# A change to a kernel

A Trainium2 kernel in raw Bass. Each change is traced through the code before it is run; then its result is given, and at the end why.

## The inputs

From the reference program:

~~~python
D_MODEL = 1024
BATCH = 1
SEQ = 256
DEPTH = 2
SSM_GROUP = 16
SSM_GROUPS = 32
SSM_WIDTH = SSM_GROUP * SSM_GROUPS
SSM_STATE = 64
N_HEADS = 8
HEAD_DIM = 64
V_DIM = 2 * HEAD_DIM
QK_WIDTH = N_HEADS * 2 * HEAD_DIM
ATTN_WIDTH = N_HEADS * V_DIM
Q_BLOCK = 128
ROPE_THETA = 10000.0
IN_COLS = SSM_WIDTH + 2 * QK_WIDTH + ATTN_WIDTH + 2 * D_MODEL
SPLITS = [SSM_WIDTH,
          SSM_WIDTH + QK_WIDTH,
          SSM_WIDTH + 2 * QK_WIDTH,
          SSM_WIDTH + 2 * QK_WIDTH + ATTN_WIDTH,
          SSM_WIDTH + 2 * QK_WIDTH + ATTN_WIDTH + D_MODEL]
D_FF = 2816
N_EXPERTS = 8
TOP_K = 2
N_DENSE = (DEPTH + 1) // 2
N_MOE = DEPTH // 2
EPS = 1e-6
SUBLN_EPS = 1e-5
kernel_name = 'hybrid_s5_diffattn_moe_trunk'
~~~

The reference program's inputs, by name, type and shape:

~~~text
x: float32 [1, 256, 1024]
positions: int32 [1, 256]
mix_norm: float32 [2, 1024]
w_in: float32 [2, 1024, 5632]
ssm_lambda_re: float32 [2, 32, 64]
ssm_lambda_im: float32 [2, 32, 64]
ssm_log_dt: float32 [2, 32]
ssm_b_re: float32 [2, 32, 64, 16]
ssm_b_im: float32 [2, 32, 64, 16]
ssm_c_re: float32 [2, 32, 16, 64]
ssm_c_im: float32 [2, 32, 16, 64]
ssm_d: float32 [2, 32, 16]
w_glu: float32 [2, 512, 512]
b_glu: float32 [2, 512]
lambda_q1: float32 [2, 64]
lambda_k1: float32 [2, 64]
lambda_q2: float32 [2, 64]
lambda_k2: float32 [2, 64]
subln: float32 [2, 128]
w_proj_ssm: float32 [2, 512, 1024]
w_proj_attn: float32 [2, 1024, 1024]
w_out: float32 [2, 1024, 1024]
ffn_norm: float32 [2, 1024]
dense_w_gate: float32 [1, 1024, 2816]
dense_w_up: float32 [1, 1024, 2816]
dense_w_down: float32 [1, 2816, 1024]
router_w: float32 [1, 1024, 8]
moe_w_gate: float32 [1, 8, 1024, 2816]
moe_w_up: float32 [1, 8, 1024, 2816]
moe_w_down: float32 [1, 8, 2816, 1024]
final_norm: float32 [1024]
~~~

## The kernel

This version passes the check below. Parts that the changes do not touch are left out, as marked.

~~~python
import math
from contextlib import ExitStack
import numpy as np
import concourse.bass as bass
from concourse import mybir
F32 = mybir.dt.float32
F32R = mybir.dt.float32r
BF16 = mybir.dt.bfloat16
I32 = mybir.dt.int32
U32 = mybir.dt.uint32
ALU = mybir.AluOpType
ACT = mybir.ActivationFunctionType
AX_X = mybir.AxisListType.X
P = 128
SEQ, D, DEPTH = 256, 1024, 2
NT = SEQ // P
KD = D // P
# ... lines 18 to 22 left out
BLK = SEQ // LAGS
# ... lines 24 to 26 left out
FF, EXPERTS = 2816, 8
FB = 256
NJ = FF // FB
# ... lines 30 to 39 left out
SEG = 33
NRAW, NW, AHEAD = 4, 3, 2
# ... lines 42 to 47 left out
PAIR_OF = [0, 1, 0, 1, 0, 1, 0, 0, 0, 3, 0, 3, 0, 3, 1, 0, 3, 1]
# ... lines 49 to 66 left out
FFN_SETUP = {4: ([("bT", 0), ("bT", 1)], [("bT", 2), ("bT", 3)]), 6: ([("tT", 0)], [])}
# ... lines 68 to 71 left out
FFN_SLOTS = [("g", 0), ("u", 0)]
for _j in range(NJ - 1):
    FFN_SLOTS += [("g", _j + 1), ("u", _j + 1), ("d", _j)]
FFN_SLOTS += [("d", NJ - 1)]
FFN_AT = {what: i for i, what in enumerate(FFN_SLOTS)}
NB = 6
ROUND_SLOTS = [(w, 0, h) for w in "gu" for h in range(2)]
ROUND_SLOTS += [("g", 1, 0), ("g", 1, 1), ("u", 1, 0), ("u", 1, 1)]
for _j in range(2, NB - 1):
    ROUND_SLOTS += [("g", _j, 0), ("d", 2 * _j - 4, 0), ("g", _j, 1), ("d", 2 * _j - 3, 0), ("u", _j, 0), ("u", _j, 1)]
ROUND_SLOTS += [("gu", NB - 1, 0), ("gu", NB - 1, 1)] + [("d", _m, 0) for _m in range(2 * NB - 6, NJ)]
ROUND_AT = {what: i for i, what in enumerate(ROUND_SLOTS)}
LAST_UP = [ROUND_AT["u" if j < NB - 1 else "gu", j, 1] for j in range(NB)]
# ... lines 85 to 101 left out
COL_AT = {n: sum(k for _, k, _ in COLUMN_ARRAYS[:i]) for i, (n, _, _) in enumerate(COLUMN_ARRAYS)}
# ... lines 103 to 107 left out
def mixer_mid(l, s):
    todo = list(SETUP_MID.get(s, [])) if l == 0 else []
    if s in (6, 8, 10, 12):
        todo.append(("qkT", (s - 4) // 2))
    if 0 <= s - 15 < HEADS:
        todo.append(("scores", s - 15))
    if 0 <= s - 16 < HEADS:
        todo.append(("wT", s - 16))
    if s == 30:
        todo.append(("mT", 1))
    return todo
def mixer_tail(l, s):
    todo = list(SETUP_TAIL.get(s, [])) if l == 0 else []
    if 0 <= s - 16 < HEADS:
        todo.append(("o", s - 16))
    if 0 <= s - 17 < HEADS:
        todo.append(("oT", s - 17))
    if s in BU_AT:
        todo.append(("bu", BU_AT[s]))
    if s in Y_AT:
        todo.append(("y", Y_AT[s]))
    if s == 27:
        todo.append(("mT", 0))
    return todo
H1_ORDER = (0, 2, 1, 3)
TR = []
for _l in range(DEPTH):
    TR += [(_l, "h1", g) for g in H1_ORDER]
    for _s in range(SEG):
        for _w, _h in mixer_mid(_l, _s) + mixer_tail(_l, _s):
            if _w in ("wT", "o", "oT", "bT", "tT"):
                TR.append((_l, _w, _h))
            if _w in ("qkT", "mT"):
# ... lines 141 to 147 stand in the diff
LAST_TR = ROUND_TR + ["ST0", "ST1"]
def block_width(j):
    return 512 if j < NB - 1 else FF - 512 * (NB - 1)
def trunk(nc, t):
    ctx = ExitStack()
    with ctx:
        here = [(nc.sbuf_base + 63) // 64 * 64]
        def at(name, shape, dt, addr):
# ... lines 156 to 169 left out
        def sem(name):
            return ctx.enter_context(nc.semaphore(name))
        x = sb("x_tok", [P, NT, D])
        a_hT = room(16384)
        hTh = at("hT_hi", [P, KD, SEQ], F32R, a_hT)
        hTl = at("hT_lo", [P, KD, SEQ], F32R, a_hT + 8192)
# ... lines 176 to 228 left out
        qT = at("qT", [P, HEADS, SEQ], F32, a_q)
        kT = at("kT", [P, HEADS, SEQ], F32, a_k)
# ... lines 231 to 237 left out
        ySh = at("yS_hi", [P, CT, SEQ], F32R, a_yh)
        ySl = at("yS_lo", [P, CT, SEQ], F32R, a_yl)
# ... lines 240 to 247 left out
        yBh = at("yB_hi", [P, KD, SEQ], F32R, a_tab + 16384)
        yBl = at("yB_lo", [P, KD, SEQ], F32R, a_tab + 24576)
# ... lines 250 to 260 left out
        glt = at("glu_tanh", [P, CT, SEQ], F32, a_rr)
# ... lines 262 to 269 left out
        act_t = at("act_ff", [P, 2 * SEQ], F32, a_q)
        sg = at("silu_g", [P, 2 * SEQ], F32, a_q + 2048)
        aTh = at("actT_hi", [P, 2, 2, SEQ], F32R, a_u)
        aTl = at("actT_lo", [P, 2, 2, SEQ], F32R, a_yh)
        hsh = at("hsT_hi", [P, KD, P], F32R, a_k)
        hsl = at("hsT_lo", [P, KD, P], F32R, a_k + 4096)
# ... lines 276 to 286 left out
        S = at("select", [P, NT, P], BF16, a_hT + 12288)
        hs_tok = at("round_rows", [P, D], F32, a_att + 2048)
        ST = at("selectT", [P, SEQ], F32R, a_att + 1024)
# ... lines 290 to 296 left out
        rw = rt("router_w", [P, KD, EXPERTS])
        rw2 = rt("router_w_parts", [P, KD, 2 * EXPERTS], F32R)
        rwh, rwl = rw2[:, :, 0:EXPERTS], rw2[:, :, EXPERTS:2 * EXPERTS]
        lgT = rt("logits_by_expert", [P, SEQ])
# ... lines 301 to 370 left out
        PS = ctx.enter_context(nc.psum_tensor("psum", [P, 8, 512], F32))
        def bank(b):
            return PS[:, b, :]
        s_raw = [sem(f"raw_landed{p}") for p in range(NR)]
        s_hi, s_lo, s_used = sem("w_hi_ready"), sem("w_lo_ready"), sem("w_used")
# ... lines 376 to 385 left out
        s_gr, s_xf, s_ft = sem("gain_row_landed"), sem("x_summed"), sem("dense_down_written")
        s_tr, s_thi = sem("tr_written"), sem("tr_hi_taken")
        s_trf = [sem("tr_free_even"), sem("tr_free_odd")]
        s_acc, s_accA, s_accV = sem("acc_written"), sem("acc_taken_act"), sem("acc_taken_dve")
        s_rope = sem("roped")
        s_bu, s_buf, s_rot = sem("bu_written"), sem("bu_taken"), sem("turned_back")
        s_yc, s_yv = sem("y_products"), sem("y_taken")
        s_gsq, s_gin, s_gth, s_yg, s_ygh, s_ygl = (sem("gelu_square"), sem("gelu_inner"), sem("gelu_tanh_ready"),
                                                   sem("gelu_ready"), sem("yS_hi_ready"), sem("yS_lo_ready"))
# ... lines 395 to 401 stand in the diff
        s_lgl = sem("logits_low_ready")
        s_M = sem("choices_ready")
        s_rwh, s_rwl = sem("router_w_hi_ready"), sem("router_w_lo_ready")
        s_S, s_ysh, s_ysl, s_scat, s_scatv = sem("select_ready"), sem("y_hi_ready"), sem("y_lo_ready"), sem("scattered"), sem("scatter_taken")
        s_fin = sem("out_ready")
        s_y0 = sem("y_first_half_written")
        s_yw, s_gadd, s_idx = sem("y_rows_stored"), sem("rows_added"), sem("row_numbers_ready")
        s_g = [sem(f"rows_fetched_{q}") for q in range(NT)]
# ... lines 410 to 415 left out
        TR0 = len(TR)
        USED_MIX, USED_FFN = 15, 2 * NJ - 1
        GU0 = NJ
        THI_H2 = 2 * (4 + HEADS + 4) + 4 + NJ
# ... lines 420 to 424 left out
        def used(seg, i, r=None):
            if seg in (0, 2):
                blk, h, n = slot_block(i)
                if blk >= WO0 and h == n - 1:
                    return s_acc, acc_count(seg // 2, blk, NT - 1)
                if h == n - 1:
                    return s_acc, 2 * (BLOCK_COUNT * (seg // 2) + blk + 1)
                mine = sum(1 for k in range(i + 1) if slot_block(k)[1] != slot_block(k)[2] - 1)
                return s_used, (0 if seg == 0 else USED_MIX + USED_FFN) + mine
            if seg == 1:
                kind, j = FFN_SLOTS[i]
                if kind == "u":
                    return s_gu, j + 1
                if (kind, j) == ("d", NJ - 1):
                    return s_ft, 4
                return s_used, USED_MIX + sum(1 for k in range(i + 1) if FFN_SLOTS[k][0] != "u")
            if i in LAST_UP:
                return s_gu, r * NB + (GU0 + LAST_UP.index(i) + 1)
            mine = sum(1 for k in range(i + 1) if k not in LAST_UP)
            return s_used, r * USED_ROUND + (USED0 + mine)
        def nslot(seg, i, r=None):
            return seg * SEG + i if seg < 3 else r * SEG + (3 * SEG + i)
# ... lines 447 to 450 left out
        def gate_bank(j):
            return 6
        def norm_bank(l, which, g):
            if (l, which) == (0, 0):
                return (4, 6, 5, 7)[g]
            return 4 + TR_AT[l, ("h1", "h2")[which], g] % 2
        def freed(n, r=None):
            if r is None:
                return s_trf[n % 2], n // 2 + 1
            return s_trf[n % 2], r * (R_TR // 2) + (n // 2 + 1)
# ... lines 461 to 473 left out
        def landed(seg, i, r=None):
# ... lines 475 to 480 left out
        def act_split(act, seg, i, r=None, ahead=False):
            s, val = landed(seg, i, r)
            act.wait_ge(s, val + 16 * ROUND_USES[ROUND_POS[i]] if ahead else val)
            if seg == 3 and (r is not PROLOGUE):
                back = before_in(ROUND_POS, i)
                if ahead:
                    s, val = used(3, back + SEG, r)
                elif back >= 0:
                    s, val = used(3, back, r)
                else:
                    s, val = used(3, back + SEG, r)
                    val = val - (NB if s is s_gu else USED_ROUND)
                act.wait_ge(s, val)
            elif seg == 3 or i < NW:
                if seg:
                    act.wait_ge(*used(seg - 1, i - NW + SEG))
            else:
                act.wait_ge(*used(seg, i - NW))
            nc.scalar.activation(split_of(seg, i)[0], raw_of(seg, i), ACT.Copy).then_inc(s_hi, 1)
        def dve_split(dve, seg, i, r=None, ahead=False):
            dve.wait_ge(s_hi, nslot(seg, i + (SEG + 1 if ahead else 1), r))
            h, l_ = split_of(seg, i)
            nc.vector.tensor_tensor(l_, raw_of(seg, i), h.bitcast(F32), ALU.subtract).then_inc(s_lo, 1)
        def split_ahead(split, eng, seg, i):
            if i + AHEAD < SEG:
                split(eng, seg, i + AHEAD)
            elif seg < 2:
                split(eng, seg + 1, i + AHEAD - SEG)
        def parts(seg, i, k):
            return [a.rearrange("p (k n) -> p k n", k=k) for a in split_of(seg, i)]
# ... lines 511 to 528 left out
        def _(sp):
            stream = t["stream"]
            def load(seg, i, src, r=None, ahead=False):
                if seg < 3:
                    before = seg * SEG + before_in(RAW_POS, i)
                    if before >= 0:
                        sp.wait_ge(s_lo, before + 1)
                elif r is PROLOGUE:
                    sp.wait_ge(s_lo, 3 * SEG + before_in(RAW_POS, i) + 1)
                else:
                    sp.wait_ge(s_lo, nslot(3, before_in(ROUND_POS, i) + (SEG + 1 if ahead else 1), r))
# ... lines 540 to 562 left out
            def shift_direct(l):
                sp.wait_ge(s_tmz, l + 1)
                sp.wait_ge(*freed(TR_AT[l, "tT", 0]))
# ... lines 566 to 625 left out
        def start_turns(own, l, V=nc.vector):
# ... lines 627 to 634 left out
        def double_turns(own, n, V=nc.vector, scratch=None):
# ... lines 636 to 802 left out
        def _(act):
# ... lines 804 to 807 left out
            def norm_sum(q, c, ready, dst):
                cs = slice(c * 512, (c + 1) * 512)
                act.wait_ge(*ready)
                nc.scalar.activation(dst[:, cs], x[:, q, cs], ACT.Square, scale=D ** -0.5,
# ... lines 812 to 818 left out
            def norm_hi(l, which, groups=range(4)):
                for g in groups:
                    n = TR_AT[l, ("h1", "h2")[which], g]
                    q, kh = g // 2, g % 2
                    act.wait_ge(s_tr, n + 1)
                    nc.scalar.activation(hTh[:, 4 * kh:4 * kh + 4, q * P:(q + 1) * P],
# ... lines 825 to 834 left out
            def setup_taken(l, w, h):
                n = TR_AT[l, w, h]
                act.wait_ge(s_tr, n + 1)
# ... lines 838 to 842 left out
                i.then_inc(s_trf[n % 2], 1)
            act_split(act, 0, 0)
            for l in range(DEPTH):
# ... lines 846 to 848 left out
                if l == 0:
                    act_split(act, seg, 1)
# ... lines 851 to 854 left out
                for s in range(SEG):
# ... lines 856 to 884 left out
                    if 0 <= s - 18 < HEADS:
                        h = s - 18
                        n = TR_AT[l, "oT", h]
                        act.wait_ge(s_tr, n + 1)
# ... lines 889 to 892 left out
                    if 0 <= s - 17 < HEADS:
                        act.wait_ge(*freed(TR_AT[l, "o", s - 17]))
# ... lines 895 to 898 left out
                    kt = GELU_AT.get(s)
# ... lines 900 to 903 left out
                    if s < SEG - 1:
                        split_ahead(act_split, act, seg, s)
                    if l == 0:
                        for w, h in SETUP_TAIL.get(s - 1, []) + SETUP_MID.get(s, []):
# ... lines 908 to 915 left out
                    if s in (6, 8, 10, 12):
                        b = (s - 4) // 2
                        dst = qT if b < 3 else kT
                        for q in range(NT):
                            n = TR_AT[l, "qkT", 2 * b + q]
                            act.wait_ge(s_tr, n + 1)
                            h0 = ((b - 1) % 2) * 4
                            nc.scalar.activation(dst[:, h0:h0 + 4, q * P:(q + 1) * P],
                                                 bank(4 + n % 2).rearrange("p (h n) -> p h n", h=4), ACT.Copy).then_inc(s_trf[n % 2], 1)
                    if 0 <= s - 15 < HEADS:
                        h = s - 15
                        act.wait_ge(s_nb, HEADS * l + h + 1)
                        if h:
                            act.wait_ge(s_tr, TR_AT[l, "wT", h - 1] + 1)
# ... lines 930 to 940 left out
                    if s in (28, 30):
                        for g in (s - 28, s - 27):
                            n = TR_AT[l, "mT", g]
                            act.wait_ge(s_tr, n + 1)
                            nc.scalar.activation(hTh[:, 2 * g:2 * g + 2, :],
                                                 bank(4 + n % 2).rearrange("p (k n) -> p k n", k=2), ACT.Copy,
                                                 scale=0.5).then_inc(s_thi, 1)
                if l == 1:
                    act.dma_start(rw[:, :, :], t["router_w"].rearrange("(c p) e -> p c e", p=P)).then_inc(s_rw, 16)
                    act_split(act, 3, 0, PROLOGUE)
                    act.wait_ge(s_rw, 16)
                    nc.scalar.activation(rwh, rw[:, :, :], ACT.Copy).then_inc(s_rwh, 1)
                for q, c in ((0, 0), (0, 1), (1, 0)):
# ... lines 954 to 981 stand in the diff
                    split_ahead(act_split, act, 1, SEG - 2)
                    for q, c in ((0, 0), (0, 1), (1, 0)):
                        norm_sum(q, c, (s_xf, 2 * q + c + 1), outsq[q])
                    norm_hi(1, 0, H1_ORDER[:1])
                    norm_sum(1, 1, (s_xf, 4), outsq[1])
                    norm_hi(1, 0, H1_ORDER[1:2])
                    act_split(act, 2, 1)
                    norm_hi(1, 0, H1_ORDER[2:])
            act_split(act, 3, 1, PROLOGUE)
# ... lines 991 to 994 left out
            act_split(act, 3, 2, PROLOGUE)
# ... lines 996 to 1002 left out
            def act_round(r, first, last=False):
                def written(name):
                    n = TR0 + ROUND_TR.index(name)
                    act.wait_ge(s_tr, r * R_TR + (n + 1))
# ... lines 1007 to 1011 left out
                for i in range(SEG):
# ... lines 1013 to 1017 left out
                    if not last or i + RAHEAD < SEG:
                        round_split(act_split, act, i, r)
                    if i in (7, 13, 19, 25):
                        act_hi((i - 7) // 6)
                    if i in LAST_UP:
                        j = LAST_UP.index(i)
                        n = block_width(j)
                        act.wait_ge(s_gu, r * NB + (GU0 + j + 1))
                        act.wait_ge(s_act, r * NB + (GU0 + j))
                        nc.scalar.activation(moe_sg[:, 0:n], bank(2 + 4 * (j % 2))[:, 0:n], ACT.Silu).then_inc(s_sg, 1)
                for c in range(2):
                    if c == 0:
                        act.wait_ge(s_y0, r + 1)
                    else:
                        act.wait_ge(s_used, r * USED_ROUND + (USED0 + USED_ROUND))
# ... lines 1033 to 1042 left out
            for k, (q, c, _) in enumerate(SCATTERS):
# ... lines 1044 to 1050 left out
        def _(dve):
            own = Own(dve, s_dve)
            V = nc.vector
            def times_gain(n, q, c, ready=None):
                cs = slice(c * 512, (c + 1) * 512)
# ... lines 1056 to 1059 left out
                own.do(V.tensor_tensor(xn[:, q, cs], x[:, q, cs], grow[:, cs], ALU.mult))
            def row_scale(n, q):
                dve.wait_ge(s_rstd, NT * n + q + 1)
                own.settle()
                for c in range(2):
                    cs = slice(c * 512, (c + 1) * 512)
                    V.tensor_scalar(xn[:, q, cs], xn[:, q, cs], rstd[:, q:q + 1], None, ALU.mult).then_inc(s_xn, 1)
# ... lines 1067 to 1100 left out
            def constants():
                dve.wait_ge(s_lame, 1)
                dve.wait_ge(s_trig, 3)
                own.do(V.tensor_tensor(nlam[:, :], lame[:, 1], lame[:, 0], ALU.subtract))
# ... lines 1105 to 1165 left out
            def b_powers(l, part):
# ... lines 1167 to 1173 left out
                if part == 0:
# ... lines 1175 to 1177 left out
                    V.tensor_tensor(Bl[l][:, 0], x1, x2, ALU.subtract).then_inc(s_bl, 1)
# ... lines 1179 to 1215 left out
            def lo_of(dst, src, hi, scale, n, last=True):
                i = V.scalar_tensor_tensor(dst, src, scale, hi.bitcast(F32), ALU.mult, ALU.subtract)
                if last:
                    i.then_inc(s_trf[n % 2], 1)
            def norm_lo(l, which, g):
# ... lines 1221 to 1224 left out
                V.tensor_tensor(hTl[at_], bank(norm_bank(l, which, g)).rearrange("p (k n) -> p k n", n=P), hTh[at_].bitcast(F32),
                                ALU.subtract).then_inc(s_trf[n % 2], 1)
            def rope(l, b, q):
                blk = BLOCK_COUNT * l + b
                dve.wait_ge(s_acc, 2 * blk + q + 1)
                if b > 1 and q == 0:
                    dve.wait_ge(s_tr, TR_AT[l, "qkT", 2 * (b - 1) + 1] + 1)
# ... lines 1232 to 1235 left out
                cs, sn, ns = cosT[:, q, :], sinT[:, q, :], nsinT[:, q, :]
# ... lines 1237 to 1248 left out
            def states(l, b):
# ... lines 1250 to 1252 left out
                cs = slice(4 * b, 4 * b + 4)
# ... lines 1254 to 1278 left out
            def out_block(l, b, tiles=range(NT)):
                pair, cs = PAIR_OF[b], slice(block_column(b), block_column(b) + 512)
# ... lines 1281 to 1295 left out
            for q in range(NT):
                dve.wait_ge(s_rstd, q + 1)
                for c in range(2):
                    cs = slice(c * 512, (c + 1) * 512)
                    V.scalar_tensor_tensor(xn[:, q, cs], x[:, q, cs], rstd[:, q:q + 1], bank(6 + c),
                                           ALU.mult, ALU.mult).then_inc(s_xn, 1)
            dve_split(dve, 0, 0)
            for l in range(DEPTH):
# ... lines 1304 to 1308 left out
                if l == 0:
                    dve_split(dve, seg, 1)
                    lambdas()
                B0 = BLOCK_COUNT * l
                for s in range(SEG):
                    kt = GELU_AT.get(s)
                    yb = bank(7)[:, (kt % 2) * 256:(kt % 2 + 1) * 256] if kt is not None else None
                    if 0 <= s - 17 < HEADS:
                        h = s - 17
                        n = TR_AT[l, "o", h]
                        dve.wait_ge(s_tr, n + 1)
                        if h:
                            dve.wait_ge(s_tr, TR_AT[l, "oT", h - 1] + 1)
                        V.tensor_copy(osb[:, :], bank(4 + n % 2)[:, 0:256]).then_inc(s_trf[n % 2], 1)
                    if 0 <= s - 16 < HEADS:
# ... lines 1324 to 1331 left out
                        for q in range(NT):
                            sl = slice(q * P, q * P + (q + 1) * P)
# ... lines 1334 to 1339 left out
                    if 0 <= s - 18 < HEADS:
                        h = s - 18
                        n = TR_AT[l, "oT", h]
# ... lines 1343 to 1347 left out
                    if 0 <= s - 16 < HEADS:
                        h = s - 16
                        n = TR_AT[l, "wT", h]
                        dve.wait_ge(s_tr, n + 1)
                        if h:
                            dve.wait_ge(s_tr, TR_AT[l, "o", h - 1] + 1)
                        V.tensor_copy(wT[:, :], bank(4 + n % 2)[:, 0:384]).then_inc(s_trf[n % 2], 1)
# ... lines 1355 to 1372 left out
                    if s == Z_LANDED_AT:
                        dve.wait_ge(s_ygh, 2 * l + 1)
                        V.scalar_tensor_tensor(by_block(ySl), by_lag(zT), 0.5, by_block(ySh).bitcast(F32),
                                               ALU.mult, ALU.subtract).then_inc(s_ygl, 1)
                    if l == 0 and s < 5:
                        split_ahead(dve_split, dve, seg, s)
# ... lines 1379 to 1392 left out
                    if s == 23:
                        dve.wait_ge(s_ygh, 2 * (l + 1))
                        V.scalar_tensor_tensor(by_block(ySl), by_lag(zT), 0.25, by_block(ySh).bitcast(F32), ALU.mult,
                                               ALU.subtract).then_inc(s_ygl, 1)
                    if s in (28, 30):
                        for g in (s - 28, s - 27):
                            n = TR_AT[l, "mT", g]
                            thi[0] += 1
                            dve.wait_ge(s_thi, thi[0])
                            lo_of(hTl[:, 2 * g:2 * g + 2, :].rearrange("p k n -> p (k n)"), bank(4 + n % 2),
                                  hTh[:, 2 * g:2 * g + 2, :].rearrange("p k n -> p (k n)"), 0.5, n)
                    if s in (25, 26, 27, 29):
                        out_block(l, {25: PS0, 26: PS0 + 1, 27: PA0, 29: PA0 + 1}[s])
                    if s in (27, 29):
                        cs = slice(0, 512) if s == 27 else slice(512, 1024)
                        dve.wait_ge(s_accV, accv[0])
                        for q in range(NT):
                            i = V.tensor_tensor(gs[:, q, cs], gs[:, q, cs], ga[:, q, cs], ALU.add)
                        i.then_inc(s_m, 1)
                    if s < SEG - 1 and (l or s >= 5):
                        split_ahead(dve_split, dve, seg, s)
# ... lines 1414 to 1420 left out
                if l:
                    dve_split(dve, 3, 0, PROLOGUE)
                    dve.wait_ge(s_rwh, 1)
                    V.tensor_tensor(rwl, rw[:, :, :], rwh.bitcast(F32), ALU.subtract).then_inc(s_rwl, 1)
                for c in range(2):
                    times_gain(n, 0, c, summed(0, c))
                if l == 0:
                    row_scale(n, 0)
                times_gain(n, 1, 0, summed(1, 0))
                if l:
                    row_scale(n, 0)
                    times_gain(n, 1, 1, summed(1, 1))
                for g in (0, 1):
                    norm_lo(l, 1, g)
# ... lines 1435 to 1454 stand in the diff
                        if j in (3, 4):
                            c_powers(1, j - 3)
                        if j == 4:
                            start_turns(own, 1)
                            own.settle()
                        if 4 <= j < 10:
# ... lines 1461 to 1469 stand in the diff
                        i = V.tensor_tensor(x[:, q, c * 512:(c + 1) * 512], x[:, q, c * 512:(c + 1) * 512],
                                            bank(2 * q + c), ALU.add)
                        i.then_inc(s_xf, 1)
                        return s_xf, 2 * q + c + 1
                    for c in range(2):
                        times_gain(2, 0, c, dense_sum(0, c))
                    half = dense_sum(1, 0)
                    row_scale(2, 0)
# ... lines 1478 to 1483 left out
                    dve_split(dve, 2, 1)
# ... lines 1485 to 1496 left out
            V.tensor_copy(lgT[0:2 * EXPERTS, :], bank(0)[0:2 * EXPERTS, 0:SEQ]).then_inc(s_lgl, 1)
            n = TR_AT[1, "logits", 0]
            dve.wait_ge(s_tr, n + 1)
# ... lines 1500 to 1502 left out
            V.tensor_tensor(lg[:, :, :], two[:, :, 0, :], lgl[:, :, :], ALU.add).then_inc(s_trf[n % 2], 1)
            dve.wait_ge(*freed(n))
# ... lines 1505 to 1511 left out
            V.tensor_tensor(ex2[:, :], top[:, :, 1], top[:, :, 0], ALU.subtract).then_inc(s_lg, 1)
# ... lines 1513 to 1521 left out
            n = TR_AT[1, "places", 0]
            dve.wait_ge(s_tr, n + 1)
# ... lines 1524 to 1526 left out
            V.tensor_copy(cnt[:, :], bank(4 + n % 2)[:, 16:24]).then_inc(s_trf[n % 2], 1)
# ... lines 1528 to 1530 left out
            dve.wait_ge(*freed(n))
# ... lines 1532 to 1550 left out
            def hs_lo(g):
                V.tensor_tensor(hsl[:, 4 * g:4 * g + 4, :].rearrange("p k n -> p (k n)"), bank(2 + g),
                                hsh[:, 4 * g:4 * g + 4, :].rearrange("p k n -> p (k n)").bitcast(F32),
                                ALU.subtract).then_inc(s_hsf, 1)
            dve_split(dve, 3, 1, PROLOGUE)
# ... lines 1556 to 1558 left out
            dve_split(dve, 3, 2, PROLOGUE)
# ... lines 1560 to 1562 left out
            def scattered():
                dve.wait_ge(s_gadd, 4)
                for k, (q, c, b) in enumerate(SCATTERS):
# ... lines 1566 to 1575 left out
            def dve_round(r, first, last=False):
# ... lines 1577 to 1582 left out
                def act_lo(j):
                    t, n = hi_taken(f"act{j}"), block_width(j)
                    V.tensor_tensor(bTl[:, j % 2, 0:n // P].rearrange("p k n -> p (k n)"), bank(4 + t % 2)[:, 0:n],
                                    bTh[:, j % 2, 0:n // P].rearrange("p k n -> p (k n)").bitcast(F32),
                                    ALU.subtract).then_inc(s_trf[t % 2], 1)
                for i in range(SEG):
# ... lines 1589 to 1594 left out
                    if last and i == SEG - 1:
                        for q in range(NT):
                            n = TR0 + LAST_TR.index(f"ST{q}")
                            dve.wait_ge(s_tr, r * R_TR + (n + 1))
                            V.tensor_copy(ST[:, q * P:(q + 1) * P], bank(4 + n % 2)[:, 0:P]).then_inc(s_trf[n % 2], 1)
# ... lines 1600 to 1604 left out
                    if not last or i + RAHEAD < SEG:
                        round_split(dve_split, dve, i, r)
# ... lines 1607 to 1613 left out
                    if i in LAST_UP[:5] or i == 28:
                        j = LAST_UP.index(i) if i in LAST_UP else 5
                        n = block_width(j)
                        dve.wait_ge(s_sg, r * NB + (GU0 + j + 1))
                        if j == 5:
                            dve.wait_ge(s_tr, r * R_TR + (TR0 + ROUND_TR.index("act4") + 1))
                        ups = bank(3 + 4 * (j % 2)) if j < NB - 1 else bank(2 + 4 * (j % 2))[:, n:2 * n]
                        V.tensor_tensor(moe_act[:, 0:n], moe_sg[:, 0:n], ups[:, 0:n], ALU.mult).then_inc(s_act, 1)
                for c in range(2 if last else 0):
                    dve.wait_ge(s_ysh, r * 2 + (2 + c + 1))
                    V.tensor_tensor(ysl[:, c * 512:(c + 1) * 512], bank(c), ysh[:, c * 512:(c + 1) * 512].bitcast(F32),
                                    ALU.subtract).then_inc(s_ysl, 1)
# ... lines 1626 to 1634 left out
            for c in range(2):
                cs = slice(c * 512, (c + 1) * 512)
                V.tensor_tensor(outt[:, 1, cs], x[:, 1, cs], gfin[:, cs], ALU.mult).then_inc(s_of, 1)
            dve.wait_ge(s_rstd, NT * 4 + 1)
            for c in range(2):
                cs = slice(c * 512, (c + 1) * 512)
                V.scalar_tensor_tensor(outt[:, 0, cs], x[:, 0, cs], rstd[:, 0:1], gfin[:, cs], ALU.mult, ALU.mult).then_inc(s_of, 1)
        @block.tensor
        def _(pe):
            mm = nc.tensor.matmul
            def mm3(out, lh, ll, rh, rl, start, stop):
                mm(out, lh, rh, start=start, stop=False)
                mm(out, ll, rh, start=False, stop=False)
                return mm(out, lh, rl, start=False, stop=stop)
            def tr_bank(n):
                if n >= 2:
                    pe.wait_ge(*freed(n - 2))
                return bank(4 + n % 2)
            def tr_bank_r(r, name):
                n = TR0 + LAST_TR.index(name)
                pe.wait_ge(*freed(n - 2, r))
                return bank(4 + n % 2)
            def transposes(dst, srcs):
                for k, s in enumerate(srcs):
                    i = nc.tensor.transpose(dst[:, k * P:(k + 1) * P], s, ident[:, :])
                i.then_inc(s_tr, 1)
            def idle_products(n, b=7):
                for _ in range(n):
                    mm(bank(b)[:, 0:P], identb[:, :], maskb[:, :], start=True, stop=True)
            def to_T(l, name, n, groups=range(4)):
                for g in groups:
                    q, kh = g // 2, g % 2
                    b = tr_bank(TR_AT[l, name, g]) if n else bank(norm_bank(0, 0, g))
                    pe.wait_ge(s_xn, 4 * n + (g + 1 if n or g % 2 == 0 else 4))
                    transposes(b, [xn[:, q, k * P:(k + 1) * P] for k in range(4 * kh, 4 * kh + 4)])
            def setup(l, w, h):
# ... lines 1671 to 1689 left out
                i.then_inc(s_tr, 1)
            def between(l, todo):
                for what, h in todo:
                    if what == "scores":
                        if h == 0:
                            acc_free(l, 5)
                            pe.wait_ge(*freed(TR_AT[l, "qkT", 9]))
# ... lines 1697 to 1713 left out
                    elif what == "o":
                        b = tr_bank(TR_AT[l, "o", h])
                        pe.wait_ge(*freed(TR_AT[l, "wT", h]))
# ... lines 1717 to 1721 left out
                        mm(b[:, P:2 * P], wT[:, 2 * P:3 * P], vh[1], start=False, stop=True).then_inc(s_tr, 1)
# ... lines 1723 to 1726 left out
                    elif what == "qkT":
                        for q in range(NT):
                            b = tr_bank(TR_AT[l, "qkT", 2 * h + q])
# ... lines 1730 to 1732 left out
                    elif what in ("bT", "tT"):
                        setup(l, what, h)
                    elif what == "bu":
                        if h == 0:
                            pe.wait_ge(s_u4, 16 * 32 * (l + 1))
                            pe.wait_ge(*freed(TR_AT[l, "bT", 2]))
                            pe.wait_ge(*freed(TR_AT[l, "bT", 3]))
                        if h or l:
                            pe.wait_ge(s_buf, QUADS * l + h)
                        for k in range(4):
                            p = 4 * h + k
                            for c in range(2):
                                for g in range(2):
                                    r = slice(64 * g, 64 * g + 64)
# ... lines 1747 to 1749 left out
                    elif what == "y":
# ... lines 1751 to 1756 left out
                        for k in range(4):
                            p = 4 * h + k
                            S = SS[:, h % 2, :, k * BLK:(k + 1) * BLK]
                            for g in range(2):
                                r = slice(64 * g, 64 * g + 64)
# ... lines 1762 to 1766 left out
                    elif what == "mT":
                        pe.wait_ge(s_m, 2 * l + h + 1)
                        for g in (2 * h, 2 * h + 1):
                            transposes(tr_bank(TR_AT[l, "mT", g]),
# ... lines 1771 to 1781 left out
            for l in range(DEPTH):
                seg = 2 * l
                if l == 0:
                    to_T(l, "h1", 0, H1_ORDER)
                else:
                    idle_products(4)
                    to_T(l, "h1", 2, H1_ORDER[:1])
                    idle_products(20)
                for s in range(SEG - 2):
# ... lines 1791 to 1800 left out
                    if blk == U_BLOCK:
                        for g in (h, 2 + h):
                            pe.wait_ge(*freed(TR_AT[l, "h1", g]))
# ... lines 1804 to 1807 left out
                    if blk == PA0:
                        pe.wait_ge(*freed(TR_AT[l, "oT", 3 + 4 * h]))
                    if blk == WO0:
                        pe.wait_ge(*freed(TR_AT[l, "mT", 1]))
                    pe.wait_ge(s_lo, nslot(seg, s) + 1)
                    H, L = parts(seg, s, 4)
                    if blk in (U_BLOCK, GLU):
                        ah, al = (hTh, hTl) if blk == U_BLOCK else (ySh, ySl)
                        for c in range(CT):
# ... lines 1817 to 1821 left out
                            for kk in range(4):
                                k = 4 * h + kk
                                cs = slice(c * P, (c + 1) * P)
                                i = mm3(o, H[:, kk, cs], L[:, kk, cs], ah[:, k, :], al[:, k, :],
# ... lines 1826 to 1828 left out
                            elif h < nh - 1 and c == CT - 1:
                                i.then_inc(s_used, 1)
                    else:
                        ah, al = ((ySh, ySl) if blk in (PS0, PS0 + 1) else (yBh, yBl) if blk in (PA0, PA0 + 1)
                                  else (hTh, hTl))
                        for q in range(NT):
                            if q:
                                if (l, s) == (1, 0):
                                    to_T(l, "h1", 2, H1_ORDER[2:])
# ... lines 1838 to 1841 left out
                            if s == 0:
                                pe.wait_ge(*freed(TR_AT[l, "h1", 2 * q]))
                            for kk in range(4):
                                k = 4 * h + kk
                                if (l, s, q, kk) == (1, 0, 0, 2):
                                    to_T(l, "h1", 2, H1_ORDER[1:2])
                                tk = slice(q * P, (q + 1) * P)
                                i = mm3(o, ah[:, k, tk], al[:, k, tk], H[:, kk, :], L[:, kk, :],
# ... lines 1850 to 1852 left out
                            elif q == NT - 1:
                                i.then_inc(s_used, 1)
                    between(l, mixer_tail(l, s))
                pe.wait_ge(*freed(TR_AT[l, "mT", 3]))
                for q in range(NT):
                    for s in (SEG - 2, SEG - 1):
                        blk, h, _ = slot_block(s)
                        if (l, q, s) == (0, 1, SEG - 1):
                            to_T(l, "h2", 2 * l + 1, [0, 1])
                        pe.wait_ge(s_lo, nslot(seg, s) + 1)
                        H, L = parts(seg, s, 4)
                        for kk in range(4):
                            k = 4 * h + kk
                            tk = slice(q * P, (q + 1) * P)
                            i = mm3(bank(2 * PAIR_OF[blk] + q), hTh[:, k, tk], hTl[:, k, tk], H[:, kk, :], L[:, kk, :],
# ... lines 1868 to 1898 stand in the diff
                            gate_up2(j + 1)
# ... lines 1900 to 1909 stand in the diff
                                            H[:, k, c * 512:(c + 1) * 512], L[:, k, c * 512:(c + 1) * 512],
                                            start=(j == 0 and k == 0), stop=(j == NJ - 1 and k == 1))
                                if j == NJ - 1:
                                    i.then_inc(s_ft, 1)
                        if j < NJ - 1:
                            i.then_inc(s_used, 1)
                        for w, h in FFN_SETUP.get(j, ([], []))[1]:
                            setup(1, w, h)
            pe.wait_ge(s_rwl, 1)
            b = bank(0)
            for h in range(2):
                for k in range(KD):
                    if h == 0 and k % 4 == 0:
                        pe.wait_ge(s_thi, THI_H2 + 3 + k // 4)
                    if h and k % 4 == 0:
                        pe.wait_ge(*freed(TR_AT[1, "h2", 2 + k // 4]))
                    i = mm(b[0:2 * EXPERTS, 0:SEQ], rw2[:, k, :], (hTh, hTl)[h][:, k, :],
                           start=(h == 0 and k == 0), stop=(h == 1 and k == KD - 1))
            i.then_inc(s_lgw, 1)
            b = tr_bank(TR_AT[1, "logits", 0])
# ... lines 1930 to 1933 left out
            i.then_inc(s_tr, 1)
            b = tr_bank(TR_AT[1, "places", 0])
            idle_products(20)
# ... lines 1937 to 1941 left out
            mm(b[:, 16:24], onesb[:, :], Mb[:, 1, :], start=False, stop=True).then_inc(s_tr, 1)
# ... lines 1943 to 1946 left out
            idle_products(12)
# ... lines 1948 to 1958 left out
            def scatter():
                pe.wait_ge(*freed(TR0 + LAST_TR.index("ST1"), last_round))
                pe.wait_ge(*freed(TR0 + LAST_TR.index("ST0"), last_round))
                for c in range(2):
                    cs = slice(c * 512, (c + 1) * 512)
                    two = [(slice(q * P, (q + 1) * P), bank(b)) for q, c_, b in SCATTERS if c_ == c]
                    pe.wait_ge(s_ysh, last_round * 2 + (2 + c + 1))
                    if c:
                        idle_products(10, b=2)
                        pe.wait_ge(s_ysl, 2)
                    for tk, b in two:
                        mm(b, ST[:, tk], ysh[:, cs], start=True, stop=False)
                    if c == 0:
                        pe.wait_ge(s_ysl, 1)
                    for tk, b in two:
                        mm(b, ST[:, tk], ysl[:, cs], start=False, stop=True).then_inc(s_scat, 1)
            def pe_round(r, last=False):
                def up(i):
                    kind, j, h = ROUND_SLOTS[i]
                    n = 512
                    if kind[0] == "g" and h == 0:
                        if j == 0:
                            pe.wait_ge(s_hsf, r * 2 + 1)
                        elif j == 1:
                            pe.wait_ge(s_act, r * NB + GU0)
                        else:
                            pe.wait_ge(s_act, r * NB + (GU0 + j - 1))
                    if (kind, j, h) == ("g", 0, 1):
                        pe.wait_ge(s_hsf, r * 2 + 2)
                    pe.wait_ge(s_lo, nslot(3, i, r) + 1)
                    nk = SLOT // n
                    H, L = parts(3, i, nk)
                    for k in range(nk):
                        m = mm3(bank(2 + 4 * (j % 2) + (kind == "u"))[:, 0:n], hsh[:, nk * h + k, :], hsl[:, nk * h + k, :],
                                H[:, k, :], L[:, k, :], start=(h == 0 and k == 0), stop=(nk * h + k == KD - 1))
                    m.then_inc(s_gu if i in LAST_UP else s_used, 1)
                def turn(j):
                    b = tr_bank_r(r, f"act{j}")
                    pe.wait_ge(s_act, r * NB + (GU0 + j + 1))
                    transposes(b, [moe_act[:, k * P:(k + 1) * P] for k in range(block_width(j) // P)])
                def down(i):
# ... lines 2000 to 2003 left out
                    pe.wait_ge(s_lo, nslot(3, i, r) + 1)
                    pe.wait_ge(*freed(TR0 + ROUND_TR.index(f"act{j}"), r))
                    H, L = parts(3, i, 2)
                    for c in range(2):
                        for k in range(2):
                            kk = 2 * (d % 2) + k
                            m = mm3(bank(c), bTh[:, j % 2, kk, :], bTl[:, j % 2, kk, :], H[:, k, c * 512:(c + 1) * 512],
                                    L[:, k, c * 512:(c + 1) * 512], start=(d == 0 and k == 0),
                                    stop=(d == NJ - 1 and k == 1))
                        if (d, c) == (NJ - 1, 0):
                            m.then_inc(s_y0, 1)
                    m.then_inc(s_used, 1)
                for i in range(SEG):
                    if last and i == SEG - 1:
                        pe.wait_ge(s_S, NT)
                        for q in range(NT):
                            b = tr_bank_r(r, f"ST{q}")
                            mm(b[:, 0:P], S[:, q, :], identb[:, :], start=True, stop=True).then_inc(s_tr, 1)
# ... lines 2022 to 2113 left out
~~~

## The check

Each version is built for the chip and then run in the instruction-level simulator with its race detector on. The run must end, and the outputs must be finite and agree with the reference within bounds. A version can fail by a data race, a semaphore race, a deadlock, NaN or inf, wrong values, a read of memory that it has not written, or a refusal by the build. The simulator fills memory that was never written with NaN and refuses most reads of bytes that still belong to an earlier tile.

## Change 1, to the kernel above

~~~diff
--- before.py
+++ after.py
@@ -141,7 +141,12 @@
                 TR += [(_l, _w, 2 * _h), (_l, _w, 2 * _h + 1)]
     TR += [(_l, "h2", g) for g in range(4)]
     if _l == 0:
-        TR += [(1, _w, _h) for _j in FFN_SETUP for _part in FFN_SETUP[_j] for _w, _h in _part]
+        TR.append((0, "aT", 0))
+        for _j in range(NJ):
+            TR += [(1, _w, _h) for _w, _h in FFN_SETUP.get(_j, ([], []))[0]]
+            if _j < NJ - 1:
+                TR.append((0, "aT", _j + 1))
+            TR += [(1, _w, _h) for _w, _h in FFN_SETUP.get(_j, ([], []))[1]]
     TR += [] if _l == 0 else [(1, "logits", 0), (1, "places", 0)]
 TR_AT = {what: n for n, what in enumerate(TR)}
 ROUND_TR = [f"act{j}" for j in range(NB)]
@@ -395,7 +400,7 @@
         s_sc, s_nb, s_ex, s_w = sem("scores_written"), sem("exp_bias_ready"), sem("exp_ready"), sem("attn_w_ready")
         s_osq, s_ors, s_on = sem("o_squared"), sem("o_rstd_ready"), sem("o_normed")
         s_m = sem("m_ready")
-        s_alo = sem("actT_lo_ready")
+        s_gu0, s_sg0, s_act0 = sem("first_tile_written"), sem("first_tile_silu"), sem("first_tile_act")
         s_gu, s_sg, s_act = sem("gate_up_written"), sem("silu_ready"), sem("act_ready")
         s_lg, s_route = sem("exp_second_ready"), sem("routed")
         s_lgw, s_rounds, s_gates = sem("logits_written"), sem("round_count_ready"), sem("gates_ready")
@@ -954,28 +959,35 @@
                     norm_sum(q, c, (s_accV, ACCV_L * (l + 1) - 3 + 2 * q + c), outsq[q])
                 norm_hi(l, 1, [0, 1])
                 norm_sum(1, 1, (s_accV, ACCV_L * (l + 1)), outsq[1])
+                if l == 0:
+                    split_ahead(act_split, act, seg, SEG - 1)
                 norm_hi(l, 1, [2, 3])
                 if l == 1:
                     act.wait_ge(s_ss, 16)
                     act.dma_start(gfin[:, :], t["final_norm"].rearrange("(o d) -> o d", o=1).to_broadcast([P, D])).then_inc(s_gf, 16)
                 if l == 0:
-                    split_ahead(act_split, act, seg, SEG - 1)
                     for j in range(NJ):
                         if j < NJ - 1:
                             split_ahead(act_split, act, 1, FFN_AT["g", j + 1] - AHEAD)
-                            split_ahead(act_split, act, 1, FFN_AT["u", j + 1] - AHEAD)
+                        act.wait_ge(s_gu0, j + 1)
+                        if j:
+                            act.wait_ge(s_act0, j)
+                        nc.scalar.activation(sg[:, 0:FB], bank(gate_bank(j))[:, 0:FB], ACT.Silu).then_inc(s_sg0, 1)
                         act.wait_ge(*used(1, FFN_AT["g", j]))
                         if j:
                             act.wait_ge(s_act, j)
-                        nc.scalar.activation(sg[:, :], bank(gate_bank(j)), ACT.Silu).then_inc(s_sg, 1)
+                        nc.scalar.activation(sg[:, FB:2 * FB], bank(gate_bank(j))[:, FB:2 * FB], ACT.Silu).then_inc(s_sg, 1)
+                        if j < NJ - 1:
+                            split_ahead(act_split, act, 1, FFN_AT["u", j + 1] - AHEAD)
                         for w, h in FFN_SETUP.get(j - 1, ([], []))[0]:
                             setup_taken(1, w, h)
                         split_ahead(act_split, act, 1, FFN_AT["d", j] - AHEAD)
                         for buf, n in FILLS[2 * j:2 * j + 2]:
                             act.dma_start((h_rows if buf == "h" else y_rows)[n, :, :].rearrange("p (k c) -> p k c", c=P),
                                           onerow.rearrange("p (o c) -> p o c", o=1).to_broadcast([P, KD, P])).then_inc(s_yz, 16)
-                        act.wait_ge(s_act, j + 1)
-                        nc.scalar.activation(aTh[:, j % 2], act_t[:, :].rearrange("p (k n) -> p k n", k=2),
+                        n = TR_AT[0, "aT", j]
+                        act.wait_ge(s_tr, n + 1)
+                        nc.scalar.activation(aTh[:, j % 2], bank(4 + n % 2).rearrange("p (k n) -> p k n", k=2),
                                              ACT.Copy).then_inc(s_thi, 1)
                         for w, h in FFN_SETUP.get(j - 1, ([], []))[1]:
                             setup_taken(1, w, h)
@@ -1435,20 +1447,25 @@
                 if l == 0:
                     times_gain(n, 1, 1, summed(1, 1))
                 row_scale(n, 1)
+                if l == 0:
+                    split_ahead(dve_split, dve, seg, SEG - 1)
                 for g in (2, 3):
                     norm_lo(l, 1, g)
                 thi[0] += 4
                 if l == 0:
-                    split_ahead(dve_split, dve, seg, SEG - 1)
                     for j in range(NJ):
                         if j < NJ - 1:
                             split_ahead(dve_split, dve, 1, FFN_AT["g", j + 1] - AHEAD)
-                            split_ahead(dve_split, dve, 1, FFN_AT["u", j + 1] - AHEAD)
+                        ups = bank(gate_bank(j) + 1)
+                        dve.wait_ge(s_sg0, j + 1)
+                        if j:
+                            dve.wait_ge(s_tr, TR_AT[0, "aT", j - 1] + 1)
+                        V.tensor_tensor(act_t[:, 0:FB], sg[:, 0:FB], ups[:, 0:FB], ALU.mult).then_inc(s_act0, 1)
                         dve.wait_ge(s_sg, j + 1)
                         dve.wait_ge(s_gu, j + 1)
-                        if j:
-                            dve.wait_ge(s_alo, j)
-                        V.tensor_tensor(act_t[:, :], sg[:, :], bank(gate_bank(j) + 1), ALU.mult).then_inc(s_act, 1)
+                        V.tensor_tensor(act_t[:, FB:2 * FB], sg[:, FB:2 * FB], ups[:, FB:2 * FB], ALU.mult).then_inc(s_act, 1)
+                        if j < NJ - 1:
+                            split_ahead(dve_split, dve, 1, FFN_AT["u", j + 1] - AHEAD)
                         split_ahead(dve_split, dve, 1, FFN_AT["d", j] - AHEAD)
                         if j in (1, 2):
                             b_powers(1, j - 1)
@@ -1461,9 +1478,10 @@
                             turns(DOUBLINGS[j - 4:j - 3])
                         thi[0] += 1
                         dve.wait_ge(s_thi, thi[0])
-                        V.tensor_tensor(aTl[:, j % 2].rearrange("p k n -> p (k n)"), act_t[:, :],
+                        n = TR_AT[0, "aT", j]
+                        V.tensor_tensor(aTl[:, j % 2].rearrange("p k n -> p (k n)"), bank(4 + n % 2),
                                         aTh[:, j % 2].rearrange("p k n -> p (k n)").bitcast(F32),
-                                        ALU.subtract).then_inc(s_alo, 1)
+                                        ALU.subtract).then_inc(s_trf[n % 2], 1)
                     split_ahead(dve_split, dve, 1, SEG - 2)
                     def dense_sum(q, c):
                         dve.wait_ge(s_ft, 2 * q + c + 1)
@@ -1868,31 +1886,40 @@
                                     start=False, stop=(kk == 3))
                         i.then_inc(s_acc, 1)
                 if l == 0:
-                    idle_products(48, b=1)
-                    to_T(l, "h2", 2 * l + 1, [2, 3])
-                    idle_products(16)
+                    idle_products(4, b=1)
                 else:
                     to_T(l, "h2", 2 * l + 1, [0, 1])
                     idle_products(36, b=1)
                     to_T(l, "h2", 2 * l + 1, [2, 3])
                     idle_products(10, b=1)
                 if l == 0:
+                    def turn2(j):
+                        b = tr_bank(TR_AT[0, "aT", j])
+                        pe.wait_ge(s_act, j + 1)
+                        transposes(b, [act_t[:, q * FB + k * P:q * FB + (k + 1) * P] for k in range(2) for q in range(NT)])
                     def gate_up2(j):
-                        for n, what in enumerate("gu"):
-                            i_ = FFN_AT[what, j]
+                        for q in range(NT):
+                            tk = slice(q * P, (q + 1) * P)
                             if j:
-                                pe.wait_ge(s_act, j)
-                            pe.wait_ge(s_lo, nslot(1, i_) + 1)
-                            H, L = parts(1, i_, KD)
-                            for c in range(2):
-                                cs = slice(c * P, (c + 1) * P)
+                                pe.wait_ge(s_act if q else s_act0, j)
+                            if (j, q) == (1, 1):
+                                turn2(0)
+                            for n, what in enumerate("gu"):
+                                i_ = FFN_AT[what, j]
+                                if (j, q, n) == (0, 0, 1):
+                                    to_T(0, "h2", 1, [2, 3])
+                                    idle_products(16, b=1)
+                                pe.wait_ge(s_lo, nslot(1, i_) + 1)
+                                H, L = parts(1, i_, KD)
                                 for k in range(KD):
-                                    if (j, n, c, k % 4) == (0, 0, 0, 0):
-                                        pe.wait_ge(*freed(TR_AT[0, "h2", 2 + k // 4]))
-                                    i = mm3(bank(gate_bank(j) + n)[:, c * SEQ:(c + 1) * SEQ], H[:, k, cs], L[:, k, cs],
-                                            hTh[:, k, :], hTl[:, k, :], start=(k == 0 and c == 0),
-                                            stop=(k == KD - 1 and c == 1))
-                            i.then_inc(s_gu if n else s_used, 1)
+                                    if j == 0 and n == 0 and k % 4 == 0:
+                                        pe.wait_ge(*freed(TR_AT[0, "h2", 2 * q + k // 4]))
+                                    i = mm3(bank(gate_bank(j) + n)[:, q * FB:(q + 1) * FB], hTh[:, k, tk], hTl[:, k, tk],
+                                            H[:, k, :], L[:, k, :], start=(k == 0 and q == 0), stop=(k == KD - 1 and q == 1))
+                                if q:
+                                    i.then_inc(s_gu if n else s_used, 1)
+                                elif n:
+                                    i.then_inc(s_gu0, 1)
                     gate_up2(0)
                     for j in range(NJ):
                         if j < NJ - 1:
@@ -1900,10 +1927,12 @@
                         for w, h in FFN_SETUP.get(j, ([], []))[0]:
                             setup(1, w, h)
                         i_ = FFN_AT["d", j]
-                        pe.wait_ge(s_alo, j + 1)
+                        pe.wait_ge(*freed(TR_AT[0, "aT", j]))
                         pe.wait_ge(s_lo, nslot(1, i_) + 1)
                         H, L = parts(1, i_, 2)
                         for q in range(NT):
+                            if q and j < NJ - 1:
+                                turn2(j + 1)
                             for c in range(2):
                                 for k in range(2):
                                     i = mm3(bank(2 * q + c), aTh[:, j % 2, k, q * P:(q + 1) * P], aTl[:, j % 2, k, q * P:(q + 1) * P],
~~~

### Trace

1. Hunks in order.
 - TR: the eleven entries `(0, "aT", j)` join the layer-0 transposes, interleaved with the FFN_SETUP entries.
 - Semaphores: `s_alo` goes; `s_gu0`, `s_sg0`, `s_act0` come.
 - ACT: the split of slot (1,1) moves before `norm_hi(l, 1, [2, 3])`; the Silu is cut into halves of 256 columns in bank 6; `aTh` is now copied from bank 4 + n%2.
 - DVE: the same split moves before `norm_lo` 2 and 3; the multiply is halved over `sg`, `act_t` and bank 7; `aTl` is taken from the transpose bank and increments `s_trf`.
 - PE: `h2` transposes 2 and 3 move inside `gate_up2(0)`; tokens become the stationary operand; `turn2` transposes `act_t`; down waits `freed(aT j)`.

2. TR order against PE issue order.
 - PE issues `turn2(0)` inside `gate_up2(1)`. Each loop j then issues setup part 0, down q=0, `turn2(j+1)`, down q=1, setup part 1.
 - TR lists aT0, then for each j part 0, aT(j+1), part 1. At j=4 this is bT0, bT1, aT5, bT2, bT3; at j=6 it is tT0, aT7. The orders agree, so `s_tr` counts name the right transposes.
 - Does the bT wait in `bu` still cover all four? With bT0=n, bT1=n+1, aT5=n+2, bT2=n+3 and bT3=n+4, freed(bT2) covers bT1 and freed(bT3) covers bT0 and aT5. It does.
 - Eleven more entries flip the parity of TR0, but the printed round code computes banks from n. The banks of `SCATTERS` are left out; `scatter` waits for both ST0 and ST1.

3. Shapes and layout.
 - With eight k parts of 256, `hTh[:, k, tk]` is [128,128] and `H[:, k, :]` is [128,256], so the output is [token, ff] in columns q*256 to q*256+255.
 - `turn2` goes over k, then q, so block 2k+q holds ff block k for token tile q. This is the `(k n)` view with n = q*128 + token. Down reads `aTh[:, j%2, k, q*P:(q+1)*P]`, which matches.
 - The fp32 transpose fills 512 columns, one bank. PE writes PSUM, and ACT and DVE read it as fp32, which is legal.

4. Written bits. `start=(k == 0 and q == 0)` clears bank 6 or 7 once. For q=1 the bits of columns 256–511 are clear, so the first product overwrites and later ones add. For j=1, q=0 the clear can come while j=0's second half is unread. The Trainium skill's PSUM page says first_mm clears bits, not data, so those values remain.

5. Is h2 ready for the early gate?
 - At j=0, q=0, k=0 and k=4 wait for freed h2 0 and 1, and q=1 waits for h2 2 and 3. The up product at q=0 follows the gate on PE and reads the same tile.
 - Have banks 6 and 7 been emptied of the mixer output? In the DVE queue `times_gain(n, 1, 0, summed(1, 0))` precedes `norm_lo` 0, whose increment the gate needs. The body of `summed` is left out.

6. Start of the loop, for deadlock.
 - PE up at q=0 needs `to_T` 2 and 3 (`s_xn` 7 and 8), then `s_lo` 35.
 - DVE gives row_scale(n,1), then split (1,1), which needs `s_hi` 35. ACT makes that after norm_sum(1,1) and before norm_hi 2.
 - The ACT split waits `used(0, 31)`, a mixer product issued before the gate. No cycle.

7. Splits in the loop: g_j = 3j-1, u_j = 3j, d_j = 3j+4 up to j=9, d10 = 32.
 - ACT at j splits slot 3j+2 after g_j, slot 3j+3 after u_j and slot 3j+4 after d_(j-1). PE does each before it needs ACT's later work.
 - j=0: slots 2, 3, 4; slot 2 waits on seg 0 slot 32.
 - j=1: slot 5 waits for g1, finished in `gate_up2(1)`. That needs `s_act` 1 and slots 2 and 3, all given at j=0.
 - d1 waits for d0, whose middle holds `turn2(1)`, waiting `s_act` 2. DVE gives that before splitting d1, and ACT gives both Silus before it too.
 - j=5: aT5 needs freed(bT0). ACT's `setup_taken` of part 0 precedes its split of d5, so down 4 can end. bT3 then needs freed(aT5), which the copy and DVE supply before part 1 is taken.
 - j=10: slot 32 waits for g10; no further gate follows. No cycle.

8. Buffers reused.
 - `sg` first half: ACT waits `s_act0` j; second half: `s_act` j.
 - `act_t`: DVE waits `s_tr` of aT(j-1) before writing the first half, and the second follows on DVE. The transposes read after `s_act` j+1.
 - `aTh[j%2]`: for j=2 ACT has waited for d1, past d0. For j=10 the count for g10 includes d8.
 - The DVE first multiply does not wait for `s_gu0`, yet `s_sg0` comes from a Silu that did.
 - `act_t` and `sg` share `a_q` with layer 1's qT; ACT writes qT after later `s_tr` counts, behind aT10.

9. Counts. `s_thi` still rises once per j, so THI_H2 holds. `s_gu`, `s_sg` and `s_act` reach 11, as GU0 expects. `s_used` still counts g and d in FFN_SLOTS order. Each `s_trf` entry is freed once, and past layer 0's `h1` PE waits n-2 before n, so increments of one parity are ordered even across ACT and DVE.

10. Same bank, different columns.
 - After `s_gu0` PE goes on to gate q=1 in `bank(6)[:, 256:512]` while ACT reads `bank(6)[:, 0:FB]`. Likewise DVE reads bank 7's first half while up q=1 writes the second, and gate j+1, q=0 waits only for `s_act0`.
 - The bytes are disjoint, so no value is overwritten. The PSUM page calls two engines in one bank and quadrant at once a collision on silicon even with disjoint columns, and nothing here orders them apart.
 - Does the check count it? The mixer's `bank(7)[:, (kt % 2) * 256:...]` alternates halves of a bank, which hints at overlap by columns in a passing version. Its waits are left out, so this is not proof. The suspicion stays open.

11. Idle products. `idle_products(16, b=1)` now runs with bank 7 about to be used, and is sent to bank 1; down 0 restarts bank 1 later with start=True. The default bank 7 would matter between up products, and it is not used there.

12. Weighing. Counts, transpose order, buffer reuse and layout all close, and no cycle is found. The riskiest new access is the first-half Silu of bank 6 beside gate q=1. Its data is ordered by `act.wait_ge(s_gu0, j + 1)`, but bank exclusion is not. If the detector counts banks rather than bytes, B would come first, in the first FFN steps. The likelier forecast is that it passes.

Verdict before the run: it passes the check (chance of passing: 64 in 100).

### Result

The version failed with a data race.

~~~text
PsumBankConflict: PSUM bank conflict (core 0): Activation READ(psum) and the earlier PE WRITE(psum) both use PSUM bank 6, partitions 0-31, and nothing orders them: the earlier instruction is PE instruction #1435 and engine Activation is only synchronized with PE instructions through #1432.
Prior Instruction I-6928 :  PE Matmult out=[dt.float32@psum_set+3328:[[4096, 128], [1, 256]]] in=[dt.float32r@w_lo_54_set+4144:[[6192, 128], [1, 256]], dt.float32r@hT_hi_50_set+128:[[2048, 128], [1, 128]]] start_tensor_calc=False stop_tensor_calc=False tile_size=(128, 128) tile_position=(0, 0) 
Current Instruction I-2018 : ACT Activation wait:S[first_tile_written]>=1 out=[dt.float32@silu_g_132_set:[[512, 128], [1, 256]]] in=[dt.float32@psum_set+3072:[[4096, 128], [1, 256]], 0, 1, 0] func=ActivationFunctionType.Silu  update:S[first_tile_silu]++1
~~~

## Trying a fix

Step 10 found this fault. The Silu that waits `first_tile_written` >= 1 reads bank 6, columns 0-255 (offset 3072), while PE instruction #1435 writes columns 256-511 (offset 3328), the gate of q=1; ACT knows PE only through #1432. One bank per token tile separates the engines.

~~~diff
--- before.py
+++ after.py
@@ -974,8 +974,8 @@
                             act.wait_ge(s_act0, j)
                         nc.scalar.activation(sg[:, 0:FB], bank(gate_bank(j))[:, 0:FB], ACT.Silu).then_inc(s_sg0, 1)
-                        act.wait_ge(*used(1, FFN_AT["g", j]))
+                        act.wait_ge(s_gu, j + 1)
                         if j:
                             act.wait_ge(s_act, j)
-                        nc.scalar.activation(sg[:, FB:2 * FB], bank(gate_bank(j))[:, FB:2 * FB], ACT.Silu).then_inc(s_sg, 1)
+                        nc.scalar.activation(sg[:, FB:2 * FB], bank(gate_bank(j) + 1)[:, 0:FB], ACT.Silu).then_inc(s_sg, 1)
                         if j < NJ - 1:
                             split_ahead(act_split, act, 1, FFN_AT["u", j + 1] - AHEAD)
@@ -1461,5 +1461,5 @@
                         if j:
                             dve.wait_ge(s_tr, TR_AT[0, "aT", j - 1] + 1)
-                        V.tensor_tensor(act_t[:, 0:FB], sg[:, 0:FB], ups[:, 0:FB], ALU.mult).then_inc(s_act0, 1)
+                        V.tensor_tensor(act_t[:, 0:FB], sg[:, 0:FB], bank(gate_bank(j))[:, FB:2 * FB], ALU.mult).then_inc(s_act0, 1)
                         dve.wait_ge(s_sg, j + 1)
                         dve.wait_ge(s_gu, j + 1)
@@ -1915,6 +1915,6 @@
                                     if j == 0 and n == 0 and k % 4 == 0:
                                         pe.wait_ge(*freed(TR_AT[0, "h2", 2 * q + k // 4]))
-                                    i = mm3(bank(gate_bank(j) + n)[:, q * FB:(q + 1) * FB], hTh[:, k, tk], hTl[:, k, tk],
-                                            H[:, k, :], L[:, k, :], start=(k == 0 and q == 0), stop=(k == KD - 1 and q == 1))
+                                    i = mm3(bank(gate_bank(j) + q)[:, n * FB:(n + 1) * FB], hTh[:, k, tk], hTl[:, k, tk],
+                                            H[:, k, :], L[:, k, :], start=(k == 0 and n == 0), stop=(k == KD - 1 and n == 1))
                                 if q:
                                     i.then_inc(s_gu if n else s_used, 1)
~~~

Bank 6 now holds gate and up of token tile 0, bank 7 those of tile 1. ACT and DVE read bank 6 after `s_gu0`, and the next writes there wait `s_act0`; bank 7 is guarded by `s_gu` and `s_act`. The second Silu now waits for up q=1, whose slot was split earlier, so no cycle appears. No count changes. A hidden fault in the transposes or the left-out setup lines remains the main risk. Chance of passing: 82 in 100.

The patched version passed the check.

The pass confirms that the bank conflict is gone and that the hunks work together; the patched version was not run on a chip. It is a cure: both halves and the early first Silu stay. It gives up the overlap of the second Silu with the up product of q=1, since that Silu now waits `s_gu`. The printed `dve.wait_ge(s_gu, j + 1)` is thereby implied by the wait on `s_sg` and could go.

## Why change 1 failed

The deciding rule is on the Trainium skill's PSUM page: accesses by two engines to one bank and quadrant must be ordered, disjoint columns or not.

Before the change ACT read the whole gate bank only after `used(1, FFN_AT["g", j])`, while PE wrote the up product to the other bank, and PE rewrote either bank only after `s_act`.

A chip would be exposed wherever the two accesses overlap in time. This kernel on a chip: not run.

The trace in hindsight. Step 10 had the fault and said that nothing orders the pair. It then left it open because the mixer's `bank(7)[:, (kt % 2) * 256:...]` halves hinted at a check by columns, with unseen waits. Step 12 turned that hint into a pass. The rule cited in step 10 counts banks and quadrants, so that rule and the printed code were enough to name the fault.

Step 4 closed too narrowly. Gate 1 at q=0 waits only `s_act0`, while ACT may still read bank 6's second half of j=0; keeping the data intact does not remove that bank conflict. Step 10 says the same of every gate j+1, which is too wide: for j of 1 or more, PE has already issued `turn2(j)`, whose `pe.wait_ge(s_act, j + 1)` orders both halves before that gate.

Step 10's further pair, DVE on bank 7's first half against up q=1, is the same kind of fault. The patched version has none of these pairs: its q=0 data all lie in bank 6 and its q=1 data in bank 7, so `s_act0` and `s_act` each guard a whole bank.

The steps on deadlock and counts, 6, 7 and 9, agree with the pass.

To carry over. When a change lets one engine read part of a PSUM tile before the rest is produced, check that the early part and the products still to come lie in different banks or different 32-partition quadrants, or that a wait orders the read and those products; disjoint columns of one bank do not separate two engines.
